# A change to a kernel

A Trainium2 kernel in raw Bass. Each change is traced through the code before it is run; then its result is given, and at the end why.

## The inputs

From the reference program:

~~~python
D_MODEL = 1024
BATCH = 1
SEQ = 256
DEPTH = 2
CHUNK = 64
N_A_LAYERS = DEPTH // 2
N_B_LAYERS = DEPTH - N_A_LAYERS
EPS = 1e-6
MA_HEADS = 8
MA_QK = 64
MA_V = D_MODEL // MA_HEADS
MA_CONV = 4
MA_QK_COLS = 2 * MA_HEADS * MA_QK
MA_PROJ = MA_QK_COLS + 2 * D_MODEL + 2 * MA_HEADS
SB_HEADS = 16
SB_DIM = D_MODEL // SB_HEADS
SB_BLOCK = 128
PEER_HEADS = 8
PEER_NKEYS = 128
PEER_EXPERTS = PEER_NKEYS * PEER_NKEYS
PEER_QDIM = 256
PEER_TOPK = 16
PEER_BLOCK = 128
N_EVEN = (DEPTH + 1) // 2
N_ODD = DEPTH // 2
DIFF_HEADS = 4
DIFF_QK_DIM = 64
DIFF_V_DIM = 2 * DIFF_QK_DIM
ATTN_Q_BLOCK = 128
MOBA_HEADS = 4
MOBA_HEAD_DIM = 128
MOBA_BLOCK = 256
MOBA_TOPK = 3
MOBA_Q_CHUNK = 64
DIFF_QK_W = DIFF_HEADS * 2 * DIFF_QK_DIM
DIFF_V_W = DIFF_HEADS * DIFF_V_DIM
MOBA_W = MOBA_HEADS * MOBA_HEAD_DIM
HY_IN_W = 2 * DIFF_QK_W + DIFF_V_W + 3 * MOBA_W
HY_MIX_W = DIFF_V_W + MOBA_W
GLA_HEADS = 4
GLA_K_W = D_MODEL // 2
GLA_V_W = D_MODEL
GLA_DK = GLA_K_W // GLA_HEADS
LN_EPS = 1e-5
def setup_inputs(seed=0):
    out = dict(first_inputs(seed))
    for name, value in second_inputs(seed + 1).items():
        if name != "x":
            out[name + "_2"] = value
    return out
def setup_inputs(seed=0):
    import zlib
    import numpy as np
    out = dict(_drawn_inputs(seed))
    spreads = {}
    factors = {'ada_b': 3.009,
     'norm_mix_g': 5.918,
     'norm_ffn_g': 4.028,
     'ma_hnorm_g': 7.322,
     'kv_ada_b': 8.0,
     'kv_norm_g': 7.892,
     'k_norm_g': 8.0,
     'sb_q_norm_g': 8.0,
     'diff_lambda_2': 2.998,
     'diff_subln_2': 30.19,
     'gla_b_gate_2': 8.0,
     'gla_norm_2': 26.594}
    for name, (base, spread) in spreads.items():
        noise = np.random.default_rng([zlib.crc32(name.encode()), seed]).standard_normal(out[name].shape)
        drawn = base * np.exp(spread * noise) if base else spread * noise
        out[name] = jnp.asarray(drawn.astype(out[name].dtype))
    for name, factor in factors.items():
        out[name] = (out[name] * factor).astype(out[name].dtype)
    return out
~~~

## The kernel

This version passes the check below. Parts that the changes do not touch are left out, as marked.

~~~python
import math
import numpy as np
import concourse.bass as bass
from concourse import mybir
from concourse.alu_op_type import AluOpType as ALU
from contextlib import ExitStack
D = 1024
# ... lines 8 to 14 stand in the diff
HIDE = 1e30
# ... lines 16 to 22 left out
FIRST = {}
POS, ADA_POS, KINDS, BOUNDS = [], [], [], []
for _name, _pattern, _n in SEGMENTS:
    FIRST[_name] = len(POS)
    BOUNDS.append((_pattern, len(KINDS), len(KINDS) + len(_pattern) * _n))
    for _kind in _pattern * _n:
# ... lines 29 to 38 stand in the diff
HEAD, BODY = 28, 24
# ... lines 40 to 44 left out
def slot(pos):
    return pos % RING
def full(pos):
    return 16 * (pos // RING + 1)
# ... lines 49 to 52 left out
def build(nc, io, out):
# ... lines 54 to 60 left out
    with ctx:
        def sem(name):
            return ctx.enter_context(nc.semaphore(name))
        def sbuf(name, shape, dtype=fp32):
            return ctx.enter_context(nc.sbuf_tensor(name, shape, dtype))
        ring = sbuf("weight_ring", [128, RING, D])
# ... lines 67 to 70 left out
        wsplit = sbuf("weight_split", [128, SPLITS, 2, D], fp32r)
        hTsplit = sbuf("hT_split", [128, 2, 8, T], fp32r)
        hidden = sbuf("hidden_split", [128, 3, 2, T], fp32r)
        mods = sbuf("mods", [128, ADA_ROWS, 8])
        gains = sbuf("gains", [128, len(NORMS), 8])
        ln_cols = sbuf("ln_columns", [128, 2 * len(LN_TURNS), 8])
        ROUTE, EDGE = T * 128, T * 128 + 768 + D
        with nc.sbuf_tensor("below_q_input", [128, ROUTE - 16 * T], fp32), nc.sbuf_tensor("q_input_split", [128, 2, 8, T], fp32r) as q_input:
            pass
        arena = sbuf("arena", [128, EDGE])
        ps = ctx.enter_context(nc.psum_tensor("ps", [128, 8, 512], fp32))
        edge_a, edge_b = arena[:, ROUTE:ROUTE + 768], arena[:, ROUTE + 768:EDGE]
        rows = arena[:, 0:3 * D].rearrange("p (r n) -> p r n", r=3)
        tok = arena[:, 3 * D:5 * D].rearrange("p (a n) -> p a n", a=TB)
# ... lines 85 to 87 left out
        HIGH, REST = 0, 1
# ... lines 89 to 111 left out
        after_dve = Chain(dve, "dve_step_done")
        after_act = Chain(act, "act_step_done")
        tile_full = [sem(f"tile_full{s}") for s in range(RING)]
        tiles_used = sem("tiles_used")
# ... lines 116 to 125 left out
        gate_spread = sem("gate_spread")
        gate_ready = sem("gate_ready")
        rows_in = sem("rows_in")
        x_half = sem("x_first_half_ready")
# ... lines 130 to 136 stand in the diff
        rms_bias = sem("rms_bias_ready")
# ... lines 138 to 144 stand in the diff
        turned_out = sem("turned_out")
        high_ready = sem("weight_high_ready")
        split_ready = sem("weight_split_ready")
        x_split_ready = sem("hT_split_ready")
# ... lines 149 to 155 left out
        def passes(out_, stationary, moving, start, stop):
            order = ((HIGH, HIGH), (HIGH, REST), (REST, HIGH))
            for n, (s_part, m_part) in enumerate(order):
                mm = pe.matmul(out_, stationary(s_part), moving(m_part), start=start and n == 0, stop=stop and n == 2,
                               skip_group_check=True)
            return mm
        def splits_until(eng, n):
            eng.wait_ge(split_ready, n)
        def high(n, i=0, step=1):
            d = stride(POS, n, step, 2) if not isinstance(i, int) else 0
            act.wait_ge(tile_full[slot(POS[n])], i * (16 * d // RING) + full(POS[n]))
            if n >= SPLITS:
                act.wait_ge(tiles_used, i * step + (n - SPLITS + 1))
            act.activation(wsplit[:, n % SPLITS, HIGH, :], ring[:, slot(POS[n]), :], ACT.Copy).then_inc(high_ready, 1)
# ... lines 170 to 172 left out
        def rest(eng, n, i=0, step=1):
            eng.wait_ge(high_ready, i * step + (n + 1))
            w = wsplit[:, n % SPLITS]
            eng.tensor_tensor(w[:, REST, :], ring[:, slot(POS[n]), :], w[:, HIGH, :].bitcast(fp32), ALU.subtract).then_inc(split_ready, 1)
        def rests_pool(n0, count):
            if n0:
                splits_until(pool, n0)
# ... lines 180 to 200 stand in the diff
                tile(c, None).then_inc(tiles_used, 1)
# ... lines 202 to 208 stand in the diff
                mm.then_inc(half_done, 1)
                tile(5, 1).then_inc(tiles_used, 1)
                tile(6, 1, (0,))
                tile(7, 1, (0,)).then_inc(third_done, 1)
                tile(6, 1, (1,)).then_inc(tiles_used, 1)
                tile(7, 1, (1,)).then_inc(tiles_used, 1)
        def lin_cols(n, dst, i=0, step=1, turn=None, moving=hTsplit):
            pe.wait_ge(split_ready, i * step + (n + 1))
            w = wsplit[:, n % SPLITS]
            for c in range(8):
# ... lines 219 to 236 stand in the diff
            act.activation(gate_w(HIGH), src, ACT.Copy).then_inc(gate_w_high, 1)
        def gate_w_dve(n, src):
            dve.wait_ge(gate_w_high, n + 1)
# ... lines 240 to 248 stand in the diff
        def turn_pe(n, src):
            for g in range(4):
                tb, cg = divmod(g, 2)
# ... lines 252 to 265 stand in the diff
            return v[:, 4 + 2 * m:6 + 2 * m, :]
        def turn_act(n):
            high = hTsplit[:, HIGH]
            for tb in range(TB):
                act.wait_ge(turned, 4 * n + 2 * tb + 1)
                act.activation(half_of(high, tb), ps[:, 4 + tb, :].rearrange("p (q t) -> p q t", q=4), ACT.Copy).then_inc(turned_out, 1)
            act.wait_ge(turned, 4 * n + 4)
            for m in range(2):
                act.activation(pair_of(high, m), ps[:, 6 + m, :].rearrange("p (c t) -> p c t", c=2), ACT.Copy).then_inc(turned_out, 1)
# ... lines 275 to 334 stand in the diff
        rstd = stat[:, 6:8]
# ... lines 336 to 339 left out
        def rms_act(k, n0=None):
# ... lines 341 to 346 left out
            if k == 0:
                act.wait_ge(ones_set, 3)
                square(0, 0, slice(0, D))
                square(1, 1, slice(0, D))
                root(0, 1, 0, rms_eps)
# ... lines 352 to 357 stand in the diff
            act.wait_ge(x_third, k)
            square(1, 1, slice(0, 512))
            act.wait_ge(x_ready, k)
# ... lines 361 to 384 stand in the diff
            dve.wait_ge(third_done, k + 1)
            gated_sum(1, slice(0, 512), x_third)
            dve.wait_ge(tiles_used, done_tiles)
            gated_sum(1, slice(512, D), x_ready)
            if rms is not None:
                rms_bias_dve(rms)
                rms_tok_dve(rms, 0)
                rms_tok_dve(rms, 1)
        def ln_act(k, n0=None, turn=None, normed=None, beside=None):
            def root(tb):
                act.wait_ge(ln_var, 2 * k + tb + 1)
                act.activation(std[:, tb:tb + 1], agg[:, tb, 1:2], ACT.Sqrt, bias=ln_eps).then_inc(ln_std, 1)
            sqrt_table_act()
            if turn is None:
                for tb in range(TB):
# ... lines 400 to 417 stand in the diff
            y = ps[:, bank + 2 * tb:bank + 2 * tb + 2, :].rearrange("p a b -> p (a b)")
            return dve.scalar_tensor_tensor(out=x[:, tb, columns], in0=x[:, tb, columns], scalar=ALPHA, in1=y[:, columns], op0=ALU.mult, op1=ALU.add)
        def ln_half_stats_dve(tb, half):
            return dve.bn_stats(bn[:, tb, half, :], x[:, tb, 512 * half:512 * half + 512])
        def ln_var_dve(tb):
# ... lines 423 to 455 stand in the diff
                    dve.wait_ge(turned, 4 * turn + 4)
# ... lines 457 to 468 left out
        def last_norm_dve(k, done_tiles):
            dve.wait_ge(rows_in, 16 * 2 * (k + 1))
            for tb in range(TB):
# ... lines 472 to 475 left out
                after_dve(ln_sum_dve(tb, slice(0, D)))
                after_dve(ln_half_stats_dve(tb, 0), ln_half_stats_dve(tb, 1))
# ... lines 478 to 499 stand in the diff
        def ada_dve(a, acc, i=0, rows=1, positions=ADA_POS):
            c = a % 8
            d = stride(positions, a, 8 * rows, 2) if not isinstance(i, int) else 0
            dve.wait_ge(tile_full[slot(positions[a])], i * (16 * d // RING) + full(positions[a]))
# ... lines 504 to 509 left out
        def mod_sum_pe(row, acc, bank, i=0):
# ... lines 511 to 516 left out
        def mod_out_dve(row, bank, i=0):
# ... lines 518 to 520 left out
        def scale_dve(norm):
            k, _, scale = NORMS[norm]
# ... lines 523 to 532 left out
        def gate_act(k, bank, dst):
            act.wait_ge(gate_spread, k + 1)
# ... lines 535 to 541 stand in the diff
# ... lines 542 to 563 left out
            def turn(i, first):
                for j in range(PAIRS):
                    up(j + 2, 2 + 2 * j, i, not first or j >= 1)
# ... lines 567 to 573 stand in the diff
# ... lines 574 to 577 left out
            first, second, third = ((n - 3, 2 * n - 3), (n - 2, 2 * n - 2), (n - 1, 2 * n - 1))
# ... lines 579 to 665 left out
        ml_gate = ml(D)
# ... lines 667 to 678 left out
        ML_O = FIRST["mlstm_out"]
# ... lines 680 to 880 left out
        def mlstm_dve():
# ... lines 882 to 997 left out
            rest(dve, ML_O + 6)
# ... lines 999 to 1005 stand in the diff
# ... lines 1006 to 1041 left out
            return pr_cols[:, n, t0:t1].unsqueeze(2).broadcast_to([128, t1 - t0, 128])
# ... lines 1043 to 1049 stand in the diff
            rests_pool(FIRST[f"peer{l}q"] + 3, 13)
            rests_pool(FIRST[f"up{l}"], HEAD)
        def peer_pe(l, turn):
            tq, tu, td = FIRST[f"peer{l}q"], FIRST[f"up{l}"], FIRST[f"down{l}"]
            norm_turn_pe(turn)
            pe.wait_ge(pr_par, 32 * (l + 1))
            def score(s):
# ... lines 1057 to 1059 left out
                for tb in range(TB):
# ... lines 1061 to 1067 stand in the diff
                lin_cols(tq + s, ps[:, s % 2, 0:T])
# ... lines 1069 to 1104 left out
            def down(j, i=0, start=False, stop=False, tb=None, halves=(0, 1)):
# ... lines 1106 to 1109 left out
                for b in range(TB) if tb is None else (tb,):
                    for half in halves:
                        mm = passes(ps[:, 2 * b + half, :], lambda part: hidden[:, j % 3, part, b * 128:(b + 1) * 128],
                                    lambda part: w[:, part, half * 512:(half + 1) * 512], start, stop)
                if tb != 0 and 1 in halves:
# ... lines 1115 to 1121 stand in the diff
                    if j == 120:
                        gate_spread_pe(1, 6)
            else:
                for j in range(BODY):
                    down(j, start=j == 0)
# ... lines 1127 to 1133 stand in the diff
            down(125, tb=0)
# ... lines 1135 to 1141 left out
        def peer_act(l, turn, norm, scaled):
# ... lines 1143 to 1149 stand in the diff
                    act.wait_ge(pr_topped, 16 * l + s - 1)
                act.activation(pr_s[:, s % 2], ps[:, 2 + s % 2, 0:T].rearrange("p (a n) -> p a n", a=2), ACT.Copy).then_inc(pr_s_out, 1)
# ... lines 1152 to 1222 left out
            gate_act(3 if l else 1, 6, edge_b)
# ... lines 1224 to 1230 stand in the diff
            def top16(src, spare, val, idx):
# ... lines 1232 to 1351 left out
                down_rest(j)
# ... lines 1353 to 1359 stand in the diff
        sb_gg = sb(2)
# ... lines 1361 to 1365 left out
        sb_gate = sb(D)
# ... lines 1367 to 1371 left out
        SB_T = FIRST["sb"]
# ... lines 1373 to 1375 left out
# ... lines 1376 to 1382 stand in the diff
            pool.memset(sb_f, 1.0).then_inc(sb_ones, 1)
        def sb_pe():
# ... lines 1385 to 1398 left out
            for c in range(8):
# ... lines 1400 to 1406 stand in the diff
# ... lines 1407 to 1478 left out
            lin_rows(FIRST["sb_out"], 0, None, True, split=sb_or)
# ... lines 1480 to 1486 stand in the diff
# ... lines 1487 to 1495 left out
            def q_in_place(n, v):
                k, shift, _ = NORMS["mix1"]
                return act.activation(v, v, ACT.Identity, scale=gains[:, k, n:n + 1], bias=mods[:, shift, n:n + 1])
            sqrt_table_act()
            act.wait_ge(sb_gg_r, 1)
            for c in range(8):
                act.wait_ge(tiles_used, SB_T + c + 1)
                square(c, c % 2)
                act.activation(sb_kT[:, c, :], ps[:, c % 2, 0:T], ACT.Copy).then_inc(sb_raw, 1)
# ... lines 1505 to 1519 stand in the diff
# ... lines 1520 to 1574 left out
# ... lines 1575 to 1595 stand in the diff
                after_dve(dve.reciprocal(r, r))
# ... lines 1597 to 1632 left out
# ... lines 1633 to 1639 stand in the diff
# ... lines 1640 to 1651 left out
        HY_T = FIRST["hy"]
# ... lines 1653 to 1663 left out
# ... lines 1664 to 1671 stand in the diff
                pool.dma_start(dst, src).then_inc(hy_par, 16)
# ... lines 1673 to 1786 left out
        def hy_act():
# ... lines 1788 to 1868 left out
# ... lines 1869 to 1877 stand in the diff
# ... lines 1878 to 1883 left out
            def rotated(u):
# ... lines 1885 to 1887 left out
                first = dve.tensor_tensor(hy_t[:, 0], hy_x[:, u % 2], cos, ALU.mult)
# ... lines 1889 to 1990 left out
# ... lines 1991 to 1997 stand in the diff
            else:
                pool.wait_ge(x_ready, 4)
# ... lines 2000 to 2004 left out
        def mlp_act(n, turn):
# ... lines 2006 to 2008 left out
            else:
# ... lines 2010 to 2023 stand in the diff
        gl_low = gl(T, parts=16)
# ... lines 2025 to 2039 left out
        GL_T = FIRST["gla"]
# ... lines 2041 to 2050 left out
                    pool.wait_ge(tiles_used, FIRST["mlp0"] + 6 + 6 * lvl + 3 * n)
# ... lines 2052 to 2057 left out
        def gla_pe():
            norm_turn_pe(7, x)
            pe.wait_ge(gl_par, 16 * 5)
# ... lines 2061 to 2067 stand in the diff
                    pe.wait_ge(gl_low_r, 1)
                    for h in range(4):
# ... lines 2070 to 2076 stand in the diff
# ... lines 2077 to 2160 left out
        def gla_gate_act():
            act.wait_ge(gl_par, 16 * 5)
# ... lines 2163 to 2169 stand in the diff
            after_act(act.activation(gl_l, gl_l, ACT.Exp, scale=-1.0))
            act.activation(gl_l, gl_l, ACT.Ln, bias=1.0).then_inc(gl_ln, 1)
            highs_act(GL_T + 4, 4)
            def decay(lvl):
# ... lines 2174 to 2177 left out
                second = gla_halves(lvl, gl_qd[:, lvl])[1]
                act.activation(second, second, ACT.Exp, scale=1.0 / 16).then_inc(gl_e, 1)
            def col_out(c):
                act.wait_ge(tiles_used, GL_C + c + 1)
                if c < 4:
                    dst, scale = gl_r[:, c], 1.0
# ... lines 2184 to 2249 left out
        def gla_dve():
# ... lines 2251 to 2257 stand in the diff
            for h in range(4):
# ... lines 2259 to 2380 left out
            rstd(3, 1)
# ... lines 2382 to 2388 stand in the diff
            eng.dma_start(x[:], io["x"]).then_inc(x_in, 16)
            eng.dma_start(c_col, io["c"]).then_inc(c_in, 16)
# ... lines 2391 to 2415 left out
        def _(eng):
# ... lines 2417 to 2430 left out
# ... lines 2431 to 2443 stand in the diff
        def _(eng):
            eng.wait_ge(consts_in, 32)
# ... lines 2446 to 2502 left out
    blank, full = np.zeros((128, 128), bool), np.ones((128, 128), bool)
# ... lines 2504 to 2507 left out
    done = np.where(later, f(0), f(1))
# ... lines 2509 to 2514 left out
        half = dim // 2
# ... lines 2516 to 2538 left out
    split = np.concatenate([
        col_tiles(ml[:, :D]), row_tiles(ml[:, D:2 * D]), col_tiles(ml[:, 2 * D:3 * D]), row_tiles(a["ma_w_out"][0]),
        col_tiles(a["peer_w_q"][0]), up_tiles(a["peer_u"][0]), down_tiles(a["peer_v"][0]),
        col_tiles(a["kv_w"][:, :D]), col_tiles(a["sb_w_q"][0]), row_tiles(a["kv_w"][:, D:]), row_tiles(a["sb_w_out"][0]),
        col_tiles(a["peer_w_q"][1]), up_tiles(a["peer_u"][1]), down_tiles(a["peer_v"][1]),
        hy_cols[[0, 4, 8, 12]], row_tiles(np.concatenate([hy[:, D:D + 512], hy[:, 2 * D + 512:]], 1)), hy_cols[[1, 5, 9, 13, 2, 6, 10, 14, 3, 7, 11, 15]],
# ... lines 2545 to 2572 left out
def kernel(**inputs):
# ... lines 2574 to 2580 stand in the diff
    r = run_bass_kernel_spmd(nc, [{"in_" + k: v for k, v in arrays.items()}], core_ids=[0])
    return r.results[0]["out"]
~~~

## The check

Each version is built for the chip and then run in the instruction-level simulator with its race detector on. The run must end, and the outputs must be finite and agree with the reference within bounds. A version can fail by a data race, a semaphore race, a deadlock, NaN or inf, wrong values, a read of memory that it has not written, or a refusal by the build. The simulator fills memory that was never written with NaN and refuses most reads of bytes that still belong to an earlier tile. The race detector takes semaphore waits and drains, with what follows from them, as order. Queue order serves between TensorE's matmuls and transposes, except in the row-tile case below; on another engine it does not order a compute instruction's write after an earlier compute instruction's read, whatever the distance. It also counts as data races, when nothing orders them, two engines on one PSUM bank and 32-partition quadrant, reads included; two matmuls from different row tiles of one tiling mode into one bank and quadrant; and two Pool instructions in which different Q7 cores both read or both write the same 16 partitions, the cores being counted from each operand's start partition. A wait on an engine's compute instruction covers its earlier compute instructions. Most reads of SBUF or PSUM bytes last written under another tensor's name are refused, padding included.

## Change 1, to the kernel above

~~~diff
--- before.py
+++ after.py
@@ -8,7 +8,7 @@
 T = 256
 TB = T // 128
 RING = 4
-SPLITS = 3
+SPLITS = 4
 EPS = 1e-6
 LN_EPS = 1e-5
 ALPHA = 4.0 ** 0.25
@@ -29,10 +29,8 @@
         (POS if _kind == "s" else ADA_POS).append(len(KINDS))
         KINDS.append(_kind)
 ADA_ROWS = len(ADA_POS) // 8
-OUT_PARTS = (5, 5, 5, 4, 5, 4, 5, 5, 5)
-OUT_BASE = [sum(OUT_PARTS[:n]) for n in range(len(OUT_PARTS))]
-SPLIT_BASE = {n: sum(k for m, k in enumerate(OUT_PARTS[:n]) if m != 3) for n in range(len(OUT_PARTS)) if n != 3}
-SPLIT_WAITS = {True: {0: 2, 2: 3, 4: 4, 6: 5}, False: {0: 2, 4: 3, 6: 4}}
+TAIL = 3
+SPLIT_TURNS = (0, 1, 2, 4, 5, 6, 7, 8)
 NORMS = {"mix0": (0, 0, 1), "ffn0": (1, 3, 4), "kv": (2, 8, 9), "mix1": (3, 6, 7), "ffn1": (4, 11, 12)}
 LN_TURNS = {6: 0, 7: 1, 8: 2}
 GATE_ROW = (2, 5, 10, 13)
@@ -130,7 +128,6 @@
         x_ready = sem("x_ready")
         x_affine = sem("x_affine_ready")
         x_third = sem("x_third_quarter_ready")
-        unit_first = sem("unit_first_quarter_ready")
         unit_third = sem("unit_third_quarter_ready")
         half_done = sem("first_half_rows_done")
         third_done = sem("third_quarter_rows_done")
@@ -138,7 +135,6 @@
         rms_std = sem("rms_std_ready")
         ln_var = sem("ln_var_ready")
         ln_std = sem("ln_std_ready")
-        ln_rstd = sem("ln_first_rstd_ready")
         squares_ready = sem("squares_ready")
         src_ready = sem("src_ready")
         turned = sem("turned")
@@ -180,21 +176,22 @@
             for n in range(n0, n0 + count):
                 rest(pool, n)
         def chunk_split(turn, c):
-            if turn is not None:
-                waits = SPLIT_WAITS[OUT_PARTS[turn] == 5]
-                if c in waits:
-                    pe.wait_ge(x_split_ready, SPLIT_BASE[turn] + waits[c])
-        def lin_rows(n0, bank, turn=None, tail=False, split=None, split0=0, between=None, rows_of=lambda part, c: hTsplit[:, part, c, :]):
+            waits = {0: 2, 4: 3, 6: 4} if turn == 5 else {0: 1, 2: 2, 4: 3, 6: 4}
+            if turn is not None and c in waits:
+                pe.wait_ge(x_split_ready, 4 * SPLIT_TURNS.index(turn) + waits[c])
+        def lin_rows(n0, bank, turn=None, tail=False, split=None, split0=0, between=None, bank_free=None, rows_of=lambda part, c: hTsplit[:, part, c, :]):
             def tile(c, tb, halves=(0, 1)):
                 if tb in (None, 0):
                     pe.wait_ge(split_ready, n0 + c + 1)
                 w = wsplit[:, (n0 + c) % SPLITS]
                 for b in range(TB) if tb is None else (tb,):
+                    if c == 0 and b == 1 and bank_free is not None:
+                        pe.wait_ge(*bank_free)
                     for half in halves:
                         mm = passes(ps[:, bank + 2 * b + half, :], lambda part: rows_of(part, c)[:, b * 128:(b + 1) * 128],
                                     lambda part: w[:, part, half * 512:(half + 1) * 512], c == 0, c == 7)
                 return mm
-            for c in range(8 - SPLITS if tail else 8):
+            for c in range(8 - TAIL if tail else 8):
                 chunk_split(turn, c)
                 if split is not None:
                     pe.wait_ge(split, split0 + c + 1)
@@ -202,7 +199,7 @@
                 if between is not None:
                     between(c)
             if tail:
-                for c in range(8 - SPLITS, 8):
+                for c in range(8 - TAIL, 8):
                     if split is not None:
                         pe.wait_ge(split, split0 + c + 1)
                     mm = tile(c, 0)
@@ -219,18 +216,23 @@
                 chunk_split(turn, c)
                 mm = passes(dst, lambda part: w[:, part, c * 128:(c + 1) * 128], lambda part: moving[:, part, c, :], c == 0, c == 7)
             mm.then_inc(tiles_used, 1)
-        def two_lin_cols(n, dsts, turn):
-            for chunks in (range(4), range(4, 8)):
-                for k, dst in enumerate(dsts):
-                    if chunks[0] == 0:
-                        pe.wait_ge(split_ready, n + k + 1)
-                    w = wsplit[:, (n + k) % SPLITS]
-                    for c in chunks:
-                        if k == 0:
-                            chunk_split(turn, c)
-                        mm = passes(dst, lambda part: w[:, part, c * 128:(c + 1) * 128], lambda part: hTsplit[:, part, c, :], c == 0, c == 7)
-                    if chunks[0]:
-                        mm.then_inc(tiles_used, 1)
+        def first_two_cols(n, dst, second, turn):
+            w, w2 = wsplit[:, n % SPLITS], wsplit[:, (n + 1) % SPLITS]
+            pe.wait_ge(split_ready, n + 1)
+            for c in range(8):
+                chunk_split(turn, c)
+                at = slice(c * 128, (c + 1) * 128)
+                mm = passes(dst, lambda part: w[:, part, at], lambda part: hTsplit[:, part, c, :], c == 0, c == 7)
+                if c == 7:
+                    mm.then_inc(tiles_used, 1)
+                if c == 0:
+                    pe.wait_ge(high_ready, n + 2)
+                for part in (HIGH, REST):
+                    pe.matmul(second, w2[:, HIGH, at], hTsplit[:, part, c, :], start=c == 0 and part == HIGH, stop=False, skip_group_check=True)
+            pe.wait_ge(split_ready, n + 2)
+            for c in range(8):
+                mm = pe.matmul(second, w2[:, REST, c * 128:(c + 1) * 128], hTsplit[:, HIGH, c, :], start=False, stop=c == 7, skip_group_check=True)
+            mm.then_inc(tiles_used, 1)
         def gate_w(part):
             return hidden[:, 0, part, 0:128].rearrange("p (c g) -> p c g", c=8)
         def gate_w_act(src):
@@ -240,9 +242,8 @@
             dve.tensor_tensor(gate_w(REST), src, gate_w(HIGH).bitcast(fp32), ALU.subtract).then_inc(gate_w_ready, 1)
         X_TURNS = {5: 4, 6: 5, 7: 6, 8: 7}
         def src_count(n):
-            return 4 * (n - sum(m < n for m in (3, *X_TURNS)))
-        HOLDS = {1: (14, 2, 2, 12, 2), 2: (14, 5, 2, 12, 0), 4: (14, 5, 2, 12, 0), 6: (0, 1, 8, 10, 1),
-                 7: (0, 7, 8, 10, 0), 8: (0, 6, 8, 10, 0)}
+            return 3 * (n - sum(m < n for m in (3, *X_TURNS)))
+        HOLDS = {1: (14, 2, 6, 2), 2: (14, 5, 6, 0), 4: (14, 5, 6, 0), 6: (14, 1, 8, 1), 7: (14, 7, 8, 0), 8: (14, 7, 8, 0)}
         def hold_pe(times, bank):
             for _ in range(times):
                 pe.transpose(ps[:, bank, 0:128], ident[:], ident[:])
@@ -252,14 +253,22 @@
                 if cg == 0 and n in X_TURNS:
                     pe.wait_ge(x_ready if tb else x_half, X_TURNS[n])
                 if g == 0 and n >= 1:
-                    pe.wait_ge(turned_out, OUT_BASE[n])
+                    pe.wait_ge(turned_out, 4 * n)
                 for q in range(4):
                     c = 4 * cg + q
                     bank, at = (6 + q // 2, T * (q % 2) + 128 * tb) if cg else (4 + tb, 128 * q)
                     mm = pe.transpose(ps[:, bank, at:at + 128], src[:, tb, c * 128:(c + 1) * 128], ident[:])
                 mm.then_inc(turned, 1)
-        def turned_half(tb):
-            return ps[:, 4 + 2 * tb, :].rearrange("p (q t) -> p q t", q=4)
+        def turned_chunk(c):
+            b = 4 + 2 * (c // 4)
+            return ps[:, b:b + 2, 128 * (c % 4):128 * (c % 4) + 128]
+        def turned_pair(m):
+            b = 4 + 2 * (m // 2)
+            return ps[:, b:b + 2, T * (m % 2):T * (m % 2) + T].rearrange("p b (c t) -> p c b t", c=2)
+        def by_token_half(v):
+            return v.rearrange("p (b t) -> p b t", b=TB)
+        def two_chunks(v, m):
+            return v[:, 2 * m:2 * m + 2, :]
         def half_of(v, tb):
             return v[:, 0:4, tb * 128:(tb + 1) * 128]
         def pair_of(v, m):
@@ -275,60 +284,46 @@
         def turn_rest_dve(n):
             high, low = (hTsplit[:, k] for k in (HIGH, REST))
             for tb in range(TB):
-                dve.wait_ge(turned_out, OUT_BASE[n] + tb + 1)
+                dve.wait_ge(turned_out, 4 * n + tb + 1)
                 dve.tensor_tensor(half_of(low, tb), ps[:, 4 + tb, :].rearrange("p (q t) -> p q t", q=4), half_of(high, tb).bitcast(fp32), ALU.subtract).then_inc(x_split_ready, 1)
             for m in range(2):
-                dve.wait_ge(turned_out, OUT_BASE[n] + 3 + m)
+                dve.wait_ge(turned_out, 4 * n + 3 + m)
                 dve.tensor_tensor(pair_of(low, m), ps[:, 6 + m, :].rearrange("p (c t) -> p c t", c=2), pair_of(high, m).bitcast(fp32),
                                   ALU.subtract).then_inc(x_split_ready, 1)
         def norm_turn_pe(n, src=tok):
-            ahead, ahead_bank, between, behind, bank = HOLDS.get(n, (0,) * 5)
+            ahead, ahead_bank, behind, bank = HOLDS.get(n, (0,) * 4)
+            hold_pe(ahead, ahead_bank)
             for g in range(4):
-                tb, cg = divmod(g, 2)
-                if cg == 0:
-                    hold_pe(between if tb else ahead, bank if tb else ahead_bank)
+                cg, tb = divmod(g, 2)
                 if n in X_TURNS:
-                    done, k = ((unit_first, n - 5), (x_half, X_TURNS[n]), (unit_third, n - 5), (x_ready, X_TURNS[n]))[g]
+                    done, k = ((x_half, X_TURNS[n]), (unit_third, n - 5), (x_half, X_TURNS[n]), (x_ready, X_TURNS[n]))[g]
                     pe.wait_ge(done, k)
                 elif n != 3:
-                    pe.wait_ge(src_ready, src_count(n) + g + 1)
+                    pe.wait_ge(src_ready, src_count(n) + (1, 2, 1, 3)[g])
                 if g == 0 and n >= 1:
-                    pe.wait_ge(turned_out, OUT_BASE[n])
+                    pe.wait_ge(turned_out, 4 * n)
                 for q in range(4):
                     c = 4 * cg + q
                     mm = pe.transpose(ps[:, 4 + g, q * 128:(q + 1) * 128], src[:, tb, c * 128:(c + 1) * 128], ident[:])
                 mm.then_inc(turned, 1)
             hold_pe(behind, bank)
-        def half_out_act(n, tb, scale, bias, normed):
-            act.wait_ge(turned, 4 * n + 2 * tb + 1)
-            for c in range(4):
-                step = act.activation(normed[:, c, tb * 128:(tb + 1) * 128], turned_half(tb)[:, c], ACT.Identity, scale=scale[:, c:c + 1], bias=bias[:, c:c + 1])
-                if c == 3 or tb and c == 1:
-                    step.then_inc(turned_out, 1)
-        def pairs_out_act(n, scale, bias, normed):
-            act.wait_ge(turned, 4 * n + 4)
-            for c in range(4, 8):
-                step = act.activation(normed[:, c].rearrange("p (b t) -> p b t", b=2), ps[:, 5:8:2, 128 * (c - 4):128 * (c - 4) + 128], ACT.Identity,
-                                      scale=scale[:, c:c + 1], bias=bias[:, c:c + 1])
+        def affine_turn_act(n, scale, bias, normed):
+            for c in range(8):
+                if c % 4 == 0:
+                    act.wait_ge(turned, 4 * n + 2 + c // 2)
+                step = act.activation(by_token_half(normed[:, c]), turned_chunk(c), ACT.Identity, scale=scale[:, c:c + 1], bias=bias[:, c:c + 1])
                 if c % 2:
                     step.then_inc(turned_out, 1)
         def modulated_turn_act(n, norm, scaled, normed=normed_low):
             k, shift, _ = NORMS[norm]
             act.wait_ge(scale_ready, scaled)
-            for tb in range(TB):
-                half_out_act(n, tb, gains[:, k], mods[:, shift], normed)
-            pairs_out_act(n, gains[:, k], mods[:, shift], normed)
-        def part_split_dve(n, part, of, normed):
-            high, low = (of(hTsplit[:, k]) for k in (HIGH, REST))
-            dve.wait_ge(turned_out, OUT_BASE[n] + part)
-            after_dve(dve.tensor_copy(high, of(normed)))
-            dve.tensor_tensor(low, of(normed), high.bitcast(fp32), ALU.subtract).then_inc(x_split_ready, 1)
+            affine_turn_act(n, gains[:, k], mods[:, shift], normed)
         def norm_turn_dve(n, normed):
-            part_split_dve(n, 1, lambda v: half_of(v, 0), normed)
-            for m in range(2):
-                part_split_dve(n, 2 + m, lambda v: v[:, 2 * m:2 * m + 2, 128:T], normed)
-            for m in range(2):
-                part_split_dve(n, 4 + m, lambda v: pair_of(v, m), normed)
+            for m in range(4):
+                high, low = (two_chunks(hTsplit[:, k], m) for k in (HIGH, REST))
+                dve.wait_ge(turned_out, 4 * n + m + 1)
+                after_dve(dve.tensor_copy(high, two_chunks(normed, m)))
+                dve.tensor_tensor(low, two_chunks(normed, m), high.bitcast(fp32), ALU.subtract).then_inc(x_split_ready, 1)
         ss = stat[:, 10:13]
         rms_eps, ln_eps, second_bias = stat[:, 81:82], stat[:, 82:83], stat[:, 83:84]
         std = stat[:, 4:6]
@@ -352,6 +347,7 @@
                 root(1, 2, 1, rms_eps)
                 return
             high(n0)
+            high(n0 + 1)
             act.wait_ge(x_half, k)
             square(0, 0, slice(0, D))
             root(0, 1, 0, rms_eps)
@@ -361,24 +357,22 @@
             square(1, 2, slice(512, D))
             act.wait_ge(rms_bias, k)
             root(1, 3, 2, second_bias)
+            high(n0 + 2)
         def rms_bias_dve(k):
             dve.wait_ge(squares_ready, squares_count(k) + 2)
             dve.tensor_scalar(second_bias, ss[:, 1:2], 1.0 / D, EPS, ALU.mult, ALU.add).then_inc(rms_bias, 1)
-        def rms_rstd_dve(k, tb):
+        def rms_tok_dve(k, tb):
             dve.wait_ge(rms_std, 2 * k + tb + 1)
             after_dve(dve.reciprocal(rstd[:, tb:tb + 1], std[:, tb:tb + 1]))
-        def rms_tok_dve(k, tb):
-            rms_rstd_dve(k, tb)
-            if k == 0:
-                dve.tensor_scalar(tok[:, tb], x[:, tb], rstd[:, tb:tb + 1], None, ALU.mult).then_inc(src_ready, 2)
-                return
-            for columns in (slice(0, 512), slice(512, D)):
+            for columns in (slice(0, 512), slice(512, D)) if tb else (slice(0, D),):
                 dve.tensor_scalar(tok[:, tb, columns], x[:, tb, columns], rstd[:, tb:tb + 1], None, ALU.mult).then_inc(src_ready, 1)
-        def residual_dve(k, gate_k, gate, done_tiles, rms=None, bank=0):
+        def residual_dve(k, gate_k, gate, done_tiles, n0, rms=None, bank=0):
             def gated_sum(tb, columns, done):
                 y = ps[:, bank + 2 * tb:bank + 2 * tb + 2, :].rearrange("p a b -> p (a b)")
                 after_dve(dve.tensor_tensor(tok[:, tb, columns], y[:, columns], gate[:, columns], ALU.mult))
                 dve.tensor_tensor(x[:, tb, columns], x[:, tb, columns], tok[:, tb, columns], ALU.add).then_inc(done, 1)
+            splits_until(dve, n0)
+            rest(dve, n0)
             dve.wait_ge(half_done, k + 1)
             dve.wait_ge(gate_ready, gate_k + 1)
             gated_sum(0, slice(0, D), x_half)
@@ -400,18 +394,15 @@
                     root(tb)
                 return
             r = LN_TURNS[turn]
-            columns = ln_cols[:, 2 * r], ln_cols[:, 2 * r + 1]
             high(n0)
+            high(n0 + 1)
             root(0)
-            high(n0 + 1)
             high(n0 + 2)
             if beside is not None:
                 beside()
             root(1)
             act.wait_ge(mods_in, 16 * 3)
-            half_out_act(turn, 0, *columns, normed)
-            half_out_act(turn, 1, *columns, normed)
-            pairs_out_act(turn, *columns, normed)
+            affine_turn_act(turn, ln_cols[:, 2 * r], ln_cols[:, 2 * r + 1], normed)
         bn = stat[:, 16:40].rearrange("p (a b c) -> p a b c", a=2, b=2)
         agg = stat[:, 40:44].rearrange("p (a b) -> p a b", a=2)
         def ln_sum_dve(tb, columns, bank=0):
@@ -423,33 +414,29 @@
             dve.bn_aggr(agg[:, tb], bn[:, tb].rearrange("p a b -> p (a b)")).then_inc(ln_var, 1)
         def ln_rstd_dve(k, tb):
             dve.wait_ge(ln_std, 2 * k + tb + 1)
-            return dve.reciprocal(rstd[:, tb:tb + 1], std[:, tb:tb + 1])
-        def ln_unit(eng, tb, half):
-            part = x[:, tb, 512 * half:512 * half + 512]
-            return eng.tensor_scalar(part, part, agg[:, tb, 0:1], rstd[:, tb:tb + 1], ALU.subtract, ALU.mult)
-        def layer_norm_dve(k, done_tiles, bank=0):
+            after_dve(dve.reciprocal(rstd[:, tb:tb + 1], std[:, tb:tb + 1]))
+        def ln_unit_dve(tb, columns):
+            part = x[:, tb, columns]
+            return dve.tensor_scalar(part, part, agg[:, tb, 0:1], rstd[:, tb:tb + 1], ALU.subtract, ALU.mult)
+        def layer_norm_dve(k, done_tiles, n0, bank=0):
+            splits_until(dve, n0)
+            rest(dve, n0)
             dve.wait_ge(half_done, 4 + k + 1)
             after_dve(ln_sum_dve(0, slice(0, D), bank))
             after_dve(ln_half_stats_dve(0, 0), ln_half_stats_dve(0, 1))
             ln_var_dve(0)
             dve.wait_ge(third_done, 4 + k + 1)
             after_dve(ln_sum_dve(1, slice(0, 512), bank))
-            ln_rstd_dve(k, 0).then_inc(ln_rstd, 1)
             ln_half_stats_dve(1, 0)
             dve.wait_ge(tiles_used, done_tiles)
             after_dve(ln_sum_dve(1, slice(512, D), bank))
             after_dve(ln_half_stats_dve(1, 1))
             ln_var_dve(1)
-            after_dve(ln_rstd_dve(k, 1))
-            ln_unit(dve, 1, 0).then_inc(unit_third, 1)
-            ln_unit(dve, 1, 1).then_inc(x_ready, 1)
-        def layer_norm_pool(k, n0):
-            pool.wait_ge(ln_rstd, k + 1)
-            ln_unit(pool, 0, 0).then_inc(unit_first, 1)
-            ln_unit(pool, 0, 1).then_inc(x_half, 1)
-            splits_until(pool, n0)
-            rest(pool, n0)
-            rest(pool, n0 + 1)
+            ln_rstd_dve(k, 0)
+            ln_unit_dve(0, slice(0, D)).then_inc(x_half, 1)
+            ln_rstd_dve(k, 1)
+            ln_unit_dve(1, slice(0, 512)).then_inc(unit_third, 1)
+            ln_unit_dve(1, slice(512, D)).then_inc(x_ready, 1)
         def affine_steps_dve(k, turn):
             def times(tb):
                 if tb == 0:
@@ -478,22 +465,12 @@
                 ln_var_dve(tb)
                 dve.wait_ge(ln_var, 2 * k + tb + 1)
                 after_dve(dve.scalar_tensor_tensor(out=x[:, tb], in0=x[:, tb], scalar=agg[:, tb, 0:1], in1=rows[:, 0], op0=ALU.subtract, op1=ALU.mult))
-                after_dve(ln_rstd_dve(k, tb))
+                ln_rstd_dve(k, tb)
                 dve.scalar_tensor_tensor(out=x[:, tb], in0=x[:, tb], scalar=rstd[:, tb:tb + 1], in1=rows[:, 1],
                                          op0=ALU.mult, op1=ALU.add).then_inc(x_ready if tb else x_half, 1)
-        def third_rest_dve(n0):
-            splits_until(dve, n0 + 2)
-            rest(dve, n0 + 2)
-        def first_rests_pool(n0):
-            splits_until(pool, n0)
-            rest(pool, n0)
-            pool.wait_ge(tiles_used, n0 + 1 - SPLITS + 1)
-            pool.wait_ge(tile_full[slot(POS[n0 + 1])], full(POS[n0 + 1]))
-            pool.tensor_copy(wsplit[:, (n0 + 1) % SPLITS, HIGH, :], ring[:, slot(POS[n0 + 1]), :]).then_inc(high_ready, 1)
-            rest(pool, n0 + 1)
-        def third_high_act(n0):
-            act.wait_ge(high_ready, n0 + 2)
-            high(n0 + 2)
+        def rests_dve(n0):
+            for n in (n0 + 1, n0 + 2):
+                rest(dve, n)
         c_col = stat[:, 64:72]
         silu_c = stat[:, 72:80]
         ones_col = stat[:, 80:81]
@@ -535,7 +512,7 @@
             act.activation(dst, ps[:, bank:bank + 2, :].rearrange("p a b -> p (a b)"), ACT.Copy).then_inc(gate_ready, 1)
         PAIRS = 6
         def up_bank(j):
-            return ps[:, 3 if j == 1 else 4 + j % 3, 0:T]
+            return ps[:, 2 + j if j < 2 else 4 + j % 3, 0:T]
         def split_wait(n0, p, i):
             pe.wait_ge(split_ready, i * (2 * PAIRS) + (n0 + p + 1))
         def dense_pe(n0, n, jbefore, turn_n):
@@ -567,7 +544,7 @@
                     if first and j == 0:
                         pe.wait_ge(activated_ready, jbefore + 2)
                     down(j, 3 + 2 * j, i, first and j == 0, False)
-            two_lin_cols(n0, (up_bank(0), up_bank(1)), turn_n)
+            first_two_cols(n0, up_bank(0), up_bank(1), turn_n)
             turn(0, True)
             with pe.Fori(1, (n - 2) // PAIRS - 1) as i:
                 turn(i, False)
@@ -999,7 +976,7 @@
             mod_out_dve(4, 3)
             scale_dve("ffn0")
             rest(dve, ML_O + 7)
-            residual_dve(0, 0, ml_gate, ML_O + 8, 1, bank=4)
+            residual_dve(0, 0, ml_gate, ML_O + 8, FIRST["peer0q"], 1, bank=4)
         pr = Place(start=EARLY * T, end=ROUTE)
         pr_sk, pr_iota16 = pr(2, 128), pr(16)
         pr_q, pr_s, pr_s2 = pr(2, T), pr(2, TB, 128), pr(TB, 128)
@@ -1043,7 +1020,6 @@
         def iotas(n):
             return iota[:].unsqueeze(1).broadcast_to([128, n, 128])
         def peer_pool(l):
-            first_rests_pool(FIRST[f"peer{l}q"])
             pool.wait_ge(x_ready, 2 * l + 1)
             pool.dma_start(pr_sk, io["sub_keys"][l]).then_inc(pr_par, 16)
             pool.dma_start(pr_iota16, io["iota"][:, 0:16]).then_inc(pr_par, 16)
@@ -1061,7 +1037,7 @@
                     mm = pe.matmul(ps[:, 2 + s % 2, tb * 128:(tb + 1) * 128], pr_q[:, s % 2, tb * 128:(tb + 1) * 128],
                                    pr_sk[:, s % 2, :], start=True, stop=True)
                 mm.then_inc(pr_scored, 1)
-            two_lin_cols(tq, (ps[:, 0, 0:T], ps[:, 1, 0:T]), turn)
+            first_two_cols(tq, ps[:, 0, 0:T], ps[:, 1, 0:T], turn)
             score(0)
             for s in range(2, 16):
                 pe.wait_ge(pr_q_out, 16 * l + s - 1)
@@ -1115,7 +1091,7 @@
                     mm.then_inc(tiles_used, 1)
                 return mm
             if l == 0:
-                for j in range(128 - SPLITS):
+                for j in range(128 - TAIL):
                     down(j, start=j == 0)
                     if j % 16 == 15 and j < 112:
                         mod_sum_pe(6 + j // 16, edge_b, 4)
@@ -1127,7 +1103,7 @@
                 with pe.Fori(1, 5) as i:
                     for k in range(BODY):
                         down(k, i)
-                for j in range(5 * BODY, 128 - SPLITS):
+                for j in range(5 * BODY, 128 - TAIL):
                     down(j)
                     if j == 5 * BODY + 2:
                         gate_spread_pe(3, 6)
@@ -1143,7 +1119,6 @@
             tq, tu, td = FIRST[f"peer{l}q"], FIRST[f"up{l}"], FIRST[f"down{l}"]
             rms_act(2 * l + 1, tq)
             modulated_turn_act(turn, norm, scaled)
-            third_high_act(tq)
             def scores_out(s):
                 act.wait_ge(pr_scored, 16 * l + s + 1)
                 if s >= 2:
@@ -1224,7 +1199,7 @@
         def peer_dve(l, turn):
             tq, tu, td = FIRST[f"peer{l}q"], FIRST[f"up{l}"], FIRST[f"down{l}"]
             norm_turn_dve(turn, normed_low)
-            third_rest_dve(tq)
+            rests_dve(tq)
             dve.wait_ge(pr_par, 32 * (l + 1))
             def both(f):
                 after_dve(*[f(tb) for tb in range(TB)])
@@ -1353,7 +1328,7 @@
             if l == 0:
                 for later in ("kv", "mix1", "ffn1"):
                     scale_dve(later)
-            residual_dve(2 * l + 1, 3 if l else 1, edge_b, td + 128, None if l else 2)
+            residual_dve(2 * l + 1, 3 if l else 1, edge_b, td + 128, HY_T if l else SB_T, None if l else 2)
         SB_TURNED = 6
         sb = Place()
         sb_pairs, sb_mask, sb_g = sb(130), sb(386), sb(2)
@@ -1376,7 +1351,6 @@
         def k_root(c):
             return ps[:, 6 + c % 2, 0:T]
         def sb_params_pool():
-            first_rests_pool(SB_T)
             pool.wait_ge(x_ready, 2)
             for dst, src in ((sb_pairs, io["sb_pairs"]), (sb_mask, io["sb_mask"]), (sb_g, io["sb_gains"])):
                 pool.dma_start(dst, src).then_inc(sb_par, 16)
@@ -1400,7 +1374,7 @@
                 if c >= 2:
                     pe.wait_ge(sb_raw, c - 1)
                 if c == 0:
-                    two_lin_cols(SB_T, (ps[:, 0, 0:T], ps[:, 1, 0:T]), 2)
+                    first_two_cols(SB_T, ps[:, 0, 0:T], ps[:, 1, 0:T], 2)
                     norm_turn_pe(3)
                 elif c >= 2:
                     lin_cols(SB_T + c, ps[:, c % 2, 0:T])
@@ -1480,7 +1454,6 @@
         def sb_act():
             rms_act(2, SB_T)
             modulated_turn_act(2, "kv", 3)
-            third_high_act(SB_T)
             sb_tiles = iter(range(SB_T + 3, SB_T + 27))
             def more_high():
                 high(next(sb_tiles))
@@ -1505,15 +1478,15 @@
                 more_high()
                 if c == 0:
                     act.wait_ge(scale_ready, 4)
-                    for tb in range(TB):
-                        act.wait_ge(turned, 4 * 3 + 2 * tb + 1)
-                        for n in range(4):
-                            step = q_in_place(n, turned_half(tb)[:, n])
-                        step.then_inc(turned_out, 1)
+                    act.wait_ge(turned, 4 * 3 + 2)
+                    for n in range(4):
+                        step = q_in_place(n, turned_chunk(n))
+                        if n % 2:
+                            step.then_inc(turned_out, 1)
                 elif c == 1:
                     act.wait_ge(turned, 4 * 3 + 4)
                     for n in range(4, 8):
-                        step = q_in_place(n, ps[:, 5:8:2, 128 * (n - 4):128 * (n - 4) + 128])
+                        step = q_in_place(n, turned_chunk(n))
                         if n % 2:
                             step.then_inc(turned_out, 1)
                 elif c == 2:
@@ -1575,21 +1548,17 @@
             highs_act(FIRST["sb_out"] + 3, 5)
         def sb_dve():
             norm_turn_dve(2, normed_low)
-            third_rest_dve(SB_T)
+            rests_dve(SB_T)
             dve.wait_ge(sb_par, 16 * 3)
             after_dve(dve.scalar_tensor_tensor(out=sb_gg[:, 0:1], in0=sb_g[:, 0:1], scalar=-8.0, in1=sb_g[:, 1:2], op0=ALU.mult, op1=ALU.mult))
             dve.memset(sb_gg[:, 1:2], 64 * EPS).then_inc(sb_gg_r, 1)
             def q_split(high, low, src):
                 after_dve(dve.tensor_copy(high, src))
                 dve.tensor_tensor(low, src, high.bitcast(fp32), ALU.subtract).then_inc(sb_hq, 1)
-            dve.wait_ge(turned_out, OUT_BASE[3] + 2)
-            for tb in range(TB):
-                if tb:
-                    dve.wait_ge(turned_out, OUT_BASE[3] + 4)
-                q_split(half_of(q_input[:, HIGH], tb), half_of(q_input[:, REST], tb), turned_half(tb))
-            for m in range(2):
-                by_half = [pair_of(q_input[:, part], m).rearrange("p c (b t) -> p c b t", b=TB) for part in (HIGH, REST)]
-                q_split(*by_half, ps[:, 5:8:2, T * m:T * m + T].rearrange("p b (c t) -> p c b t", c=2))
+            for m in range(4):
+                dve.wait_ge(turned_out, 4 * 3 + (2, 4)[m // 2])
+                by_half = [two_chunks(q_input[:, part], m).rearrange("p c (b t) -> p c b t", b=TB) for part in (HIGH, REST)]
+                q_split(*by_half, turned_pair(m))
             for c in range(8):
                 dve.wait_ge(sb_std_r, c + 1)
                 r = k_root(c)
@@ -1633,7 +1602,7 @@
             splits_until(dve, FIRST["sb_out"] + 3)
             for n in range(3, 8):
                 rest(dve, FIRST["sb_out"] + n)
-            residual_dve(2, 2, sb_gate, FIRST["sb_out"] + 8, 3)
+            residual_dve(2, 2, sb_gate, FIRST["sb_out"] + 8, FIRST["peer1q"], 3)
         hy = Place(2 * D)
         hy_v = hy(TB, D)
         hy_rope, hy_swap = hy(4, T), hy(2, 128)
@@ -1664,8 +1633,6 @@
         def value_bank(u):
             return {5: 2, 6: 1, 7: 0}[u] if u >= 5 else 7
         def hy_params_pool():
-            splits_until(pool, HY_T)
-            rest(pool, HY_T)
             pool.wait_ge(x_ready, 4)
             for dst, src in ((hy_rope, io["hy_rope"]), (hy_swap, io["hy_swap"]), (hy_mask, io["hy_mask"]), (hy_subln, io["diff_subln"]),
                              (hy_lam.rearrange("p a b -> p (a b)"), io["diff_lambda"].partition_broadcast(128))):
@@ -1869,9 +1836,7 @@
             ln_act(0, FIRST["mlp0"], 6, normed_tok)
         def hy_dve():
             turn_rest_dve(5)
-            splits_until(dve, HY_T + 1)
-            rest(dve, HY_T + 1)
-            rest(dve, HY_T + 2)
+            rests_dve(HY_T)
             after_dve(dve.memset(hy_dk, 0.0))
             dve.wait_ge(hy_par, 16 * 5)
             l4 = hy_lam.rearrange("p (a b) n -> p a b n", b=2)
@@ -1991,7 +1956,7 @@
             rstd(3, 1)
             scaled(3)
             out_rest(6, hy_o[:, 3])
-            layer_norm_dve(0, HY_T + 32, bank=4)
+            layer_norm_dve(0, HY_T + 32, FIRST["mlp0"], bank=4)
         def ln_pool(k, dst):
             if k:
                 pool.wait_ge(x_affine, k)
@@ -2010,14 +1975,14 @@
                 ln_act(1, GL_T, 7, gl_normed, gla_gate_act)
         def mlp_dve(n, turn):
             norm_turn_dve(turn, normed_tok)
-            third_rest_dve(FIRST[f"mlp{n}"])
+            rests_dve(FIRST[f"mlp{n}"])
             times, plus = affine_steps_dve(2 * n, turn)
             dense_dve(FIRST[f"mlp{n}"], 32, 256 + 32 * n, 32 * n, lambda j, i: activated[:, j % 3, :],
                       (None, None, lambda: times(0), lambda: plus(0), lambda: times(1), lambda: plus(1)))
             if n:
                 last_norm_dve(3, FIRST["mlp1"] + 64)
             else:
-                layer_norm_dve(1, FIRST["mlp0"] + 64)
+                layer_norm_dve(1, FIRST["mlp0"] + 64, GL_T)
         gl = Place(2 * D, EDGE)
         gl_wl, gl_wu, gl_bg = gl(8, 16), gl(512, parts=16), gl(4)
         gl_mask, gl_norm = gl(GLA_LEVELS, 128), gl(2)
@@ -2061,7 +2026,7 @@
             pe.wait_ge(gate_w_ready, 2)
             for c in range(8):
                 chunk_split(7, c)
-                mm = passes(ps[0:16, 4, 0:T], lambda part: gate_w(part)[:, c, :], lambda part: hTsplit[:, part, c, :], c == 0, c == 7)
+                mm = passes(ps[0:16, 3, 0:T], lambda part: gate_w(part)[:, c, :], lambda part: hTsplit[:, part, c, :], c == 0, c == 7)
             mm.then_inc(gl_low_d, 1)
             def gates(c):
                 if c == 0:
@@ -2070,7 +2035,7 @@
                         mm = pe.matmul(ps[:, 6 + h // 2, T * (h % 2):T * (h % 2) + T], gl_wu[:, h * 128:(h + 1) * 128], gl_low, start=True, stop=True)
                         if h % 2:
                             mm.then_inc(gl_gd, 1)
-            lin_rows(GL_T, 0, between=gates)
+            lin_rows(GL_T, 0, between=gates, bank_free=(gl_low_r, 1))
             for c in range(12):
                 if c >= 2:
                     pe.wait_ge(gl_cols, c - 1)
@@ -2163,7 +2128,7 @@
             gate_w_act(gl_wl)
         def gla_act():
             act.wait_ge(gl_low_d, 1)
-            act.activation(gl_low, ps[0:16, 4, 0:T], ACT.Copy).then_inc(gl_low_r, 1)
+            act.activation(gl_low, ps[0:16, 3, 0:T], ACT.Copy).then_inc(gl_low_r, 1)
             act.activation(stat[:, 9:10], ident[:, 0:1], ACT.Exp)
             highs_act(GL_T + 3, 1)
             act.wait_ge(gl_abs, 1)
@@ -2251,7 +2216,7 @@
             dve.wait_ge(gl_par, 16 * 5)
             gate_w_dve(1, gl_wl)
             norm_turn_dve(7, gl_normed)
-            third_rest_dve(GL_T)
+            rests_dve(GL_T)
             rest(dve, GL_T + 3)
             dve.wait_ge(gl_one_set, 1)
             g, l = gla_flat(gl_g), gla_flat(gl_l)
@@ -2382,7 +2347,7 @@
             out(3)
             out_rest(3)
             affine_dve(1, 7)
-            layer_norm_dve(2, GL_T + 32)
+            layer_norm_dve(2, GL_T + 32, FIRST["mlp1"])
         block = ctx.enter_context(nc.Block())
         @block.sync
         def _(eng):
@@ -2431,13 +2396,10 @@
             hy_params_pool()
             ln_pool(0, rows)
             rests_pool(HY_T + 27, 5)
-            layer_norm_pool(0, FIRST["mlp0"])
             ln_pool(1, rows)
             gla_zero_pool()
             gla_pool()
-            layer_norm_pool(1, GL_T)
             rests_pool(GL_T + 27, 5)
-            layer_norm_pool(2, FIRST["mlp1"])
             ln_pool(2, rows)
             ln_pool(3, rows)
         @block.tensor
@@ -2574,7 +2536,7 @@
     import concourse.bacc as bacc
     from concourse.bass_utils import run_bass_kernel_spmd
     arrays = lay_out({k: np.asarray(v) for k, v in inputs.items()})
-    nc = bacc.Bacc("TRN2", target_bir_lowering=False, num_devices=1)
+    nc = bacc.Bacc("TRN2", target_bir_lowering=False, num_devices=1, dynamic_dma_scratch_size=8192)
     io = {k: nc.dram_tensor("in_" + k, v.shape, mybir.dt.float32, kind="ExternalInput").ap() for k, v in arrays.items()}
     out = nc.dram_tensor("out", (1, T, D), mybir.dt.float32, kind="ExternalOutput").ap()
     build(nc, io, out)
~~~

### Trace

1. Hunks in order.
- SPLITS goes 3 to 4. OUT_PARTS, OUT_BASE and the split tables go; TAIL=3 and SPLIT_TURNS arrive. unit_first and ln_rstd are dropped.
- chunk_split gets new counts, lin_rows gets bank_free, and first_two_cols replaces two_lin_cols.
- src_ready goes to 3 per turn, and HOLDS changes. norm_turn_pe runs by column group and then token block.
- affine_turn_act and norm_turn_dve work in four chunk pairs.
- The first rest (n0) moves from Pool to DVE, highs n0+1 and n0+2 are done by ACT, and the LN unit step moves to DVE.
- up_bank(0) goes from bank 4 to 2. The turn 3 evacuation is re-cut. The gla low product moves from bank 4 to 3.
- dynamic_dma_scratch_size is 8192.

2. Space. wsplit is [128, SPLITS, 2, D] at 4 bytes: 24576 B becomes 32768 B, so +8192 B. The Trainium skill's SBUF page gives 16 KiB of descriptor scratch by default; 8192 gives back 8192 B. The net is zero. q_input and arena both follow wsplit and shift together, so the overlay still matches. Pool DMAs have half the ring; the printed ones are parameter loads of modest row counts. No printed line shows an overflow.

3. Do loops keep `n % SPLITS` fixed under 4? The dense loop steps 2*PAIRS = 12 tiles and peer BODY = 24; both divide by 4. Tail uses TAIL = 3, as 8-3 = 5 before. `hidden[:, j % 3]` is independent of it.

4. Turned layout. With `cg, tb = divmod(g, 2)`, g0 is cg0/tb0 in bank 4, g1 cg0/tb1 in 5, g2 cg1/tb0 in 6, g3 cg1/tb1 in 7. turned_chunk(c) takes banks 4+2(c//4) and the next, columns 128(c%4): c=0 banks 4,5; c=5 banks 6,7 columns 128:256. affine_turn_act waits turned 4n+2 at c=0 and 4n+4 at c=4. ACT reads 4,5 while PE writes 6,7: distinct banks. Increments after c=1,3,5,7 make 4.

5. Counts. norm_turn_dve waits 4n+1..4n+4 and adds 4 to x_split_ready. Turn 5 (turn_pe/turn_act) has two halves and two pairs, also 4. Turn 3 adds two in c==0 and two in c==1, 4, and nothing to x_split_ready. Index of turn 5 in SPLIT_TURNS is 4, base 16 = turns 0,1,2,4. Turn 5 chunk 0 waits +2, both token halves; other turns' chunk 0 waits +1, chunks 0,1 of all tokens. These agree.

6. src_ready: tb0 adds 1, tb1 adds 2. src_count(1)=3, (2)=6, (4)=3*(4-1)=9. Offsets (1,2,1,3): g2 needs tb0 only, g3 the second half of tb1. For n=1 the residual sits in banks 4-7: can g1 overwrite bank 5 early? src_ready 2 follows tb1's sum, so all four banks are read. For n=6, g0 waits x_half (banks 4,5 read) and g1 unit_third 1, after every ln_sum. Ordered.

7. first_two_cols. It waits split_ready n+1, then at c=0 high_ready n+2. Second gets HIGH·HIGH and HIGH·REST for eight chunks, and after split_ready n+2 REST·HIGH: the same three products. Start is only at c==0, HIGH. The destinations are banks 0/1 or 2/3, so one start does not clear the other's has_written bits. DVE writes w2's REST while PE reads w2's HIGH: disjoint bytes. tiles_used rises for n, then n+1.

8. Can ACT block before x_half? high(n0) needs tiles_used n0-3, chunk 4 of a tail. high(n0+1) needs n0-2, given by `tile(5, 1).then_inc`, after half_done. PE reaches it without ACT. high(n0+2) needs n0-1; in ln_act it comes before root(1), and PE gives it in tile(6, 1, (1,)) unaided. DVE's rest(n0) in residual_dve needs split_ready n0 and high_ready n0+1, neither depending on x. No cycle.

9. The hy case: residual_dve(3) now does rest(HY_T) before x is made. This needs hy_act to take high(HY_T) before turn_act(5). hy_act's opening is left out. The old Pool `rest(pool, HY_T)` stood before wait x_ready 4, which fits an early high but does not prove it.

10. Cross-engine order of split_ready. layer_norm_dve(0) waits splits_until(mlp0), fed by rests_pool(HY_T + 27, 5), which Pool issues after ln_pool(0). layer_norm_dve(2) waits on Pool's GL_T+27..31, after gla_pool. rests_pool(n0+3) still waits for DVE's n0+2. The removed Pool blocks waited on ln_rstd and splits_until; ln_pool(k) has its own x_affine wait and gla_zero_pool its tiles_used wait.

11. LN units on DVE. ln_rstd_dve waits ln_std, which ACT raises after ln_var, so agg and the stats reads of x are complete. Its reciprocal is inside after_dve before the unit reads rstd. In rms_tok_dve the write of tok after gated_sum's read is ordered through x_half or x_ready, ACT's square and rms_std.

12. Early start against ACT's reads of banks 4-7: chunk 0 may run while ACT still drains them. Dense uses up_bank 2 and 3, peer and sb 0 and 1. Before mlp1, banks 2,3 were summed before x_ready, which norm_turn_pe(8) waited on. Down writes banks 0-3 only after activated_ready jbefore+2. mlstm's first product bank is not printed.

13. gla: low in bank 3, read by ACT, gl_low_r. lin_rows writes banks 0,1 for b=0; `if c == 0 and b == 1` waits gl_low_r 1 before banks 2,3. ACT's copy waits only gl_low_d, so no cycle.

14. Turn 3: q_split m=0,1 waits 12+2, after ACT finished banks 4,5; m=2,3 waits 12+4. turned_pair(m) gives c, b, t matching q_input's view. sb_hq 2 still means chunks 0-3 and 4 means all, so chunk waits of the old form stay true. Which bank writes wait on it is left out.

15. Holds. n=6 writes bank 1, n=7 and n=8 bank 7, now before the source waits. For n=7, turn 6's reads of bank 7 precede x_split_ready, already awaited; up banks are 4-6. For n=8, any late reader of bank 7 in gla is unprinted, though the output projection waits on its inputs. Behind holds in bank 0 come after x_ready.

16. Weighing. No printed line gives a fault. The riskiest new access is the low product in bank 3 under lin_rows, closed by `pe.wait_ge(*bank_free)`. What remains is unprinted: hy_act's first highs, mlstm's first bank, which bank writes wait on `sb_hq`, and bank 7 at the end of gla. The forecast is a pass.

Verdict before the run: it passes the check (chance of passing: 77 in 100).

### Result

The version passed the check. It also gave the right result on a Trainium2 chip.

## Why change 1 passed

A near version failed with a data race:

~~~text
PsumBankConflict: PSUM bank conflict (core 0): PE WRITE(ps) and the earlier Activation READ(ps) both use PSUM bank 7, partitions 0-31, and nothing orders them: the earlier instruction is Activation instruction #1030 and engine PE is only synchronized with Activation instructions through #1029.
Prior Instruction I-21309 : ACT Activation wait:S[gate_spread]>=2 out=[dt.float32@arena_set+33536:[[34560, 128], [1, 1024]]] in=[dt.float32@ps_set+3072:[[4096, 128], [1, 1024]], 0, 1, 0] func=ActivationFunctionType.Copy  update:S[gate_ready]++1
[cut]
~~~

From that version to this one:

~~~diff
--- before.py
+++ after.py
@@ -244,5 +244,5 @@
         def src_count(n):
             return 3 * (n - sum(m < n for m in (3, *X_TURNS)))
-        HOLDS = {1: (14, 2, 6, 2), 2: (14, 7, 6, 0), 4: (14, 7, 6, 0), 6: (14, 1, 8, 1), 7: (14, 7, 8, 0), 8: (14, 7, 8, 0)}
+        HOLDS = {1: (14, 2, 6, 2), 2: (14, 5, 6, 0), 4: (14, 5, 6, 0), 6: (14, 1, 8, 1), 7: (14, 7, 8, 0), 8: (14, 7, 8, 0)}
         def hold_pe(times, bank):
             for _ in range(times):
~~~

The easiest place to break is the warm-up writes that `norm_turn_pe` issues through `hold_pe(ahead, ahead_bank)`, before any source wait. For turn 2 they follow the first peer block, where `gate_act(3 if l else 1, 6, edge_b)` makes ACT copy `ps[:, bank:bank + 2, :]`, banks 6 and 7.

`HOLDS` keeps the turn 2 and turn 4 entries at `(14, 5, 6, 0)`, so the 14 early transposes write bank 5, outside that copy. The later real writes into banks 6 and 7 are ordered: they wait on `src_ready`, which DVE raises after `dve.wait_ge(gate_ready, gate_k + 1)`.

The near version has 7 in both entries. Its message shows the ACT read at `ps_set+3072`, six banks of 512 words in, 1024 long, behind `wait:S[gate_spread]>=2`: gate 1, thus the first peer block. PE was synchronized only through #1029, and the read is #1030. The PE write is not named by id, but the two versions differ only in the early holds of turns 2 and 4, and gate 1's copy belongs to the block just before turn 2, so it is turn 2's hold. The message stops at the first conflict, so turn 4 with bank 7 is not run separately.

The deciding rule stands in the stated check, the message and the Trainium skill's PSUM page: two engines on one bank and quadrant need an order, reads included.

The trace in hindsight. The forecast was right. Steps 5 to 8 and 13 carry the restructuring: recounted, the `x_split_ready` base of 16 for turn 5, the `tiles_used` needs n0-3, n0-2 and n0-1, and the `bank_free` wait all hold.

Step 15 has the gap that matters. It looks for late readers only for the early holds of turns 7 and 8, merely names turn 6's bank, and passes over turns 1, 2 and 4, so bank 5 is never set against gate 1's read of banks 6 and 7. Step 10's list of removed waits also omits `first_rests_pool`'s waits on `tiles_used` and `tile_full`.

Steps 9, 12 and 15 left open hy_act's first highs, mlstm's first bank and bank 7 at the end of gla; the passing run settles them for the checker.

To carry over. When dummy PE transposes are issued ahead of the source waits, check for each turn that no other engine may still be reading the chosen PSUM bank, including a two-bank copy whose completion only a later wait covers.
